# A change to a kernel

A Trainium2 kernel in Tile. Each change is traced through the code before it is run; then its result is given, and at the end why.

## The inputs

From the reference program:

~~~python
D_MODEL = 1024
BATCH = 1
SEQ = 256
DEPTH = 1
CHUNK = 64
D_CONV = D_MODEL
CONV_WIDTH = 31
D_SGU = D_MODEL
SGU_BLOCK = 128
SGU_GROUPS = 8
SGU_GROUP_DIM = D_SGU // SGU_GROUPS
D_IN = 2 * D_CONV + 2 * D_SGU + 2 * D_MODEL
SPLITS = (D_CONV, 2 * D_CONV, 2 * D_CONV + 2 * D_SGU, 2 * D_CONV + 2 * D_SGU + D_MODEL)
N_EXPERTS = 32
TOP_K = 4
D_EXPERT = D_MODEL
SWIGLU_LIMIT = 7.0
SWIGLU_ALPHA = 1.702
MOE_BLOCK = 128
LN_EPS = 1e-5
DEEPNORM_ALPHA = float((2 * DEPTH) ** 0.25)
DEEPNORM_BETA = float((8 * DEPTH) ** -0.25)
DEPTH_2 = 2
N_MIXERS = 2
N_POOL_LAYERS = (DEPTH_2 + 1) // 2
N_GDN_LAYERS = DEPTH_2 // 2
PLE_DIM = 256
D_FF = 4 * D_MODEL
POOL_WINDOWS = (2, 4, 8, 16)
N_POOL_GROUPS = len(POOL_WINDOWS)
POOL_GROUP = D_MODEL // N_POOL_GROUPS
GDN_HEADS = 8
GDN_HEAD_DIM = 128
GDN_KEY_DIM = GDN_HEADS * GDN_HEAD_DIM
GDN_VAL_DIM = GDN_HEADS * GDN_HEAD_DIM
GDN_CONV_DIM = 2 * GDN_KEY_DIM + GDN_VAL_DIM
CONV_WIDTH_2 = 4
RMS_EPS = 1e-6
L2_EPS = 1e-6
def setup_inputs(seed=0):
    out = dict(first_inputs(seed))
    for name, value in second_inputs(seed + 1).items():
        if name != "x":
            out[name + "_2"] = value
    return out
def setup_inputs(seed=0):
    import zlib
    import numpy as np
    out = dict(_drawn_inputs(seed))
    spreads = {}
    factors = {'b_mod': 4.473,
     'b_in': 8.0,
     'conv_b': 8.0,
     'ln_a_g': 8.0,
     'ln_a_b': 33.121,
     'b_a': 23.851,
     'ln_v_g': 8.0,
     'ln_v_b': 38.342,
     'b_s': 7.676,
     'b_b': 25.721,
     'b_out': 8.0,
     'b_router': 22.125,
     'b_gu': 8.0,
     'b_dn': 8.0,
     'post2_b': 3.048,
     'pool_b_2': 4.198,
     'gdn_norm_w_2': 25.824,
     'ple_gate_b_2': 8.0}
    for name, (base, spread) in spreads.items():
        noise = np.random.default_rng([zlib.crc32(name.encode()), seed]).standard_normal(out[name].shape)
        drawn = base * np.exp(spread * noise) if base else spread * noise
        out[name] = __import__('jax').numpy.asarray(drawn.astype(out[name].dtype))
    for name, factor in factors.items():
        out[name] = (out[name] * factor).astype(out[name].dtype)
    return out
~~~

## The kernel

This version passes the check below. Parts that the changes do not touch are left out, as marked.

~~~python
from contextlib import ExitStack, nullcontext
from itertools import chain, cycle
import concourse.bass as bass
import concourse.tile as tile
from concourse import mybir
from concourse.bass import ds
from concourse._compat import with_exitstack
F32 = mybir.dt.float32
F32R = mybir.dt.float32r
I32 = mybir.dt.int32
U32 = mybir.dt.uint32
AF = mybir.ActivationFunctionType
OP = mybir.AluOpType
AX = mybir.AxisListType
PSUM = bass.MemoryType.PSUM
T = 256
D = 1024
KT = 8
# ... lines 19 to 21 left out
N_ALL = 31
# ... lines 23 to 33 left out
NO = 3
# ... lines 35 to 40 left out
def dram(ap, offset, steps):
    return bass.AP(tensor=ap.tensor, offset=ap.offset + offset, ap=steps)
def fin(g):
    for _ in g:
        pass
class K:
    def __init__(self, tc, ins, out, ctx, dbg=None):
# ... lines 48 to 51 left out
        self.wp = ctx.enter_context(tc.tile_pool(name="wp", bufs=6))
        self.s8p = ctx.enter_context(tc.tile_pool(name="s8p", bufs=7))
        self.ps = ctx.enter_context(tc.tile_pool(name="ps", bufs=1, space=PSUM))
# ... lines 55 to 59 left out
        return self.ps.tile(shape, F32, name=self.uid("pb"), tag="bank", bufs=4)
    def dbank(self, shape):
        return self.ps.tile(shape, F32, name=self.uid("pd"), tag="pgu", bufs=4)
    def t(self, pool, shape, dt=F32, tag=None, bufs=None):
        n = self.uid(tag or "t")
        kw = {}
        if bufs is not None:
            kw["bufs"] = bufs
        return pool.tile(shape, dt, name=n, tag=tag or n, **kw)
    def s8(self, shape, dt=F32):
        return self.s8p.tile(shape, dt, name=self.uid("a8"), tag="s8")
    def s4(self, shape, dt=F32):
        return self.s4p.tile(shape, dt, name=self.uid("a4"), tag="s4")
    def s2(self, shape, dt=F32):
        return self.s2p.tile(shape, dt, name=self.uid("a2"), tag="s2")
    def split2(self, src, shape):
        nc = self.nc
        h, l = self.s2(shape, F32R), self.s2(shape, F32R)
        self.copied = nc.scalar.copy(h, src).ins
        self.halved = nc.vector.tensor_tensor(l, src, h.bitcast(F32), op=OP.subtract).ins
        return h, l
# ... lines 81 to 127 left out
    def split(self, pool, src, shape, tag, bufs=1, eng="a"):
# ... lines 129 to 149 left out
    def fm_steps(self, ps, wh, wl, xh, xl, n=2):
# ... lines 151 to 157 left out
    def dense_fm(self, ap, base, C, c0, xh, xl, ahead=None):
        w = self.wload(ap, base, C, 0, KT, c0, 256) if ahead is None else None
        ps = self.dbank([128, 2, T])
        for f in range(2):
            ws = self.wsplit(w[:, :, f * 128:f * 128 + 128]) if ahead is None else ahead[f]
# ... lines 163 to 166 left out
        for (tt, h), acc in accs.items():
# ... lines 168 to 174 left out
    def dense_tm(self, ap, base, C, c0, xh, xl, bias=None, c0b=0, bank=None, late=False):
# ... lines 176 to 182 left out
        for kc in range(0, KT, 4):
            w = self.wload(ap, base, C, kc * 128, 4, c0, 512)
            for a in range(0, 4, 2):
                ws = self.wsplit(w[:, a:a + 2])
# ... lines 187 to 237 left out
        ps = self.bank([128, 512])
# ... lines 239 to 265 left out
    def _phase_a(self, st, keep):
        nc, tc, i = self.nc, self.tc, self.i
        pa = self.pa = st.enter_context(tc.tile_pool(name="pa", bufs=1))
        self.hl = st.enter_context(tc.tile_pool(name="hla", bufs=3))
# ... lines 270 to 276 left out
        for tt in range(TT):
# ... lines 278 to 296 left out
        for tt in range(TT):
# ... lines 298 to 300 left out
        hh = self.s8([128, KT, T], F32R)
# ... lines 302 to 309 left out
        W = 6 * D
# ... lines 311 to 326 left out
        for j in range(4):
            pg, pv = self.dbank([128, 2, T]), self.dbank([128, 2, T])
# ... lines 329 to 361 left out
        for tt in range(TT):
# ... lines 363 to 368 left out
        ws = self.s4([128, 8, 128], F32)
# ... lines 370 to 420 left out
        for o, c0 in ((gb, 5), (ga, 4)):
            for j in range(4):
                p = self.dense_fm(i["w_in"], 0, W, c0 * D + j * 256, hh, hl)
                for f in range(2):
                    k = 2 * j + f
                    gate = nc.scalar.activation(o[:, k], p[:, f], AF.Sigmoid,
                                                bias=b_in[:, c0 * 8 + k:c0 * 8 + k + 1]).ins
# ... lines 428 to 440 left out
        for tt in range(TT):
# ... lines 442 to 448 left out
        for tt, pss in enumerate(rows):
# ... lines 450 to 454 left out
        ah = self.s8([128, KT, T], F32R)
        al = self.s8([128, KT, T], F32R)
# ... lines 457 to 492 left out
        keep.update(x1=x1, h2h=h2h, h2l=h2l)
# ... lines 494 to 500 left out
        s2 = []
        for tt in range(TT):
# ... lines 503 to 510 left out
        for tt in range(TT):
# ... lines 512 to 532 left out
        for tt in range(TT):
# ... lines 534 to 538 left out
    def route_consts(self):
        nc, i, c, E = self.nc, self.i, self.const, 32
        N = E
# ... lines 542 to 548 left out
        for cap in (128, 64, 32):
# ... lines 550 to 558 left out
        self.lg = self.t(c, [128, TT, E], F32, "lg")
# ... lines 560 to 568 left out
    def top4(self, pl, tt):
        nc, sm, N = self.nc, self.sm, 32
        br = self.rt[1]
        lg, W, M = self.lg[:, tt], self.W[:, tt], self.M[:, tt]
        nc.vector.tensor_tensor(lg, pl, br, op=OP.add)
# ... lines 574 to 588 left out
        nc.scalar.activation(ex, m8[:, 0:4], AF.Exp, bias=nm, accum_out=es)
# ... lines 590 to 594 left out
    def route(self, pb, p1, first):
        nc, sm = self.nc, self.sm
        E = N = 32
        wr, br, iota1, pcol = self.rt
        lg, W, M = self.lg, self.W, self.M
        iotaE = self.iotaE
        self.show("lg", lg)
        self.show("Wt", W)
        for tt in range(TT):
            pp = self.bank([128, N])
            if tt:
                nc.tensor.matmul(pp, self.ones, M[:, 0], start=True, stop=False)
            nc.tensor.matmul(pp, self.upper, M[:, tt], start=tt == 0, stop=True)
            nc.vector.scalar_tensor_tensor(p1[:, tt], pp, 1.0, M[:, tt], op0=OP.add, op1=OP.mult)
        pc = self.bank([N, E + 32])
        for tt in range(TT):
            nc.tensor.matmul(pc[:, :E], self.ones[:, :N], M[:, tt, :E], start=tt == 0, stop=tt == 1)
        for tt in range(TT):
# ... lines 613 to 615 left out
        nc.vector.scalar_tensor_tensor(key, pc[:, :E], 32.0, iotaE[:N, :E], op0=OP.mult, op1=OP.subtract)
# ... lines 617 to 620 left out
        nc.vector.scalar_tensor_tensor(kc, cc, 32.0, pcol, op0=OP.mult, op1=OP.subtract)
# ... lines 622 to 626 left out
        PP = self.t(pb, [N, 2, E], F32, "PP")
# ... lines 628 to 632 left out
        fin(first)
        pT = self.t(pb, [N, 2, T], F32, "pTr")
        tab = self.t(pb, [128, 4, TT, E], F32, "tab")
        def permute(z, pos, less=None):
            pr = self.bank([128, 2, TT, E])
            for tt in range(TT):
                for q in range(2):
                    x = pT[:, 1] if q else pos
# ... lines 641 to 645 left out
        def by_rank():
# ... lines 647 to 650 left out
            nc.vector.tensor_copy(pT, ptp)
            permute(0, pT[:, 0])
        def leftovers():
# ... lines 654 to 676 left out
            pos = self.s4([N, T])
            nc.vector.tensor_scalar(pos, pT[:, 0], base, None, op0=OP.subtract)
            less = self.s4([N, 128])
# ... lines 680 to 686 left out
        return pT, PP, eid, tab, by_rank, leftovers
    def onehot(self, oh, ow, pos, wt, r, cap, tts=range(TT)):
        nc = self.nc
        for tt in tts:
            nc.vector.tensor_scalar(oh[:, tt], self.iotas[128][:, :cap], pos[:, tt, r:r + 1], None, op0=OP.is_equal)
            nc.vector.tensor_scalar(ow[:, tt], self.iotas[128 if cap == 96 else cap], pos[:, tt, r:r + 1], wt[:, tt, r:r + 1],
# ... lines 693 to 703 left out
    def gathered(self, o, ps, k):
        self.nc.scalar.activation(o, ps, AF.Identity, bias=self.mod[:, 24 + k:25 + k], scale=self.mod[:, 32 + k:33 + k])
    def ex_gu(self, x, e, xe, off, cap):
        nc = self.nc
        n = cap // 32
        x["pg"] = pg = [self.ps.tile([128, 512], F32, name=self.uid("pgu"), tag="pgu", bufs=4) for _ in range(n)]
        for k in range(KT):
# ... lines 711 to 720 left out
            if k == 4 and x.get("n"):
                self.mid = ld.ins
            if k == 6 and x.get("n") == 0:
                x["dn"] = [self.dn_load(self.s8([128, 2, D]), e, 0)]
            if k == 7 and x.get("n") == 0:
                half = [self.dn_half(e, 6), self.dn_half(e, 7)]
                x["dn"] += [self.dn_load(self.s8([128, 2, D]), e, c) for c in (1, 2)] + [half]
                self.mid = self.ld
            for q in range(n if cap == 96 else 1):
                for c in range(4):
                    sl = slice(off, off + cap)
                    if n == 4:
                        o = pg[c]
                    elif n == 2:
                        o = pg[c % 2][64 * (c // 2):64 * (c // 2) + 64]
                    else:
                        o, sl = pg[q][32 * c:32 * c + 32], slice(off + 32 * q, off + 32 * q + 32)
                    nc.tensor.matmul(o, xe[:, k, sl], w[c], start=k == 0, stop=k == KT - 1, skip_group_check=True)
            yield
    def ex_evict(self, x, cap):
        pg = x["pg"]
        n = len(pg)
        x["gs"] = gs = self.s8([128, n * 512]) if n > 2 else self.s4([128, n * 512])
        for c in range(n):
            self.nc.scalar.copy(gs[:, c * 512:c * 512 + 512], pg[c])
    def ex_act(self, x, cap, bg):
        nc, pb, gs = self.nc, self.pb, x["gs"]
        x["act"] = act = self.s4([128, KT, cap])
        nb = len(x["pg"])
        for b in range(nb):
            pt = self.bank([128, 512])
            if cap == 128:
                for f in range(2):
                    for a in range(2):
                        nc.tensor.transpose(pt[:, (2 * f + a) * 128:(2 * f + a) * 128 + 128],
                                            gs[:, a * D + (2 * b + f) * 128:a * D + (2 * b + f) * 128 + 128], self.ident)
            else:
                for f in range(4):
                    nc.tensor.transpose(pt[:, f * 128:f * 128 + 128], gs[:, (4 * b + f) * 128:(4 * b + f) * 128 + 128],
                                        self.ident)
            quads = cap in (32, 96)
            if quads:
                sh = [128, 2, 4, 32]
                p = pt.rearrange("p (q a g c) -> p a g q c", q=4, a=2, g=2)
                bias = lambda a: bg[:, 8 * a:8 * a + 8].rearrange("p (g q) -> p g q", g=2)[:, :, :, None].to_broadcast(sh)
                av = act.rearrange("p (g q) c -> p g q c", g=2)[:, :, :, 32 * b:32 * b + 32]
            else:
                nf = 256 // cap
                sh = [128, nf, cap]
                p = pt.rearrange("p (f a c) -> p a f c", f=nf, a=2)
                bias = lambda a: bg[:, 8 * a + nf * b:8 * a + nf * b + nf, None].to_broadcast(sh)
                av = act[:, nf * b:nf * b + nf]
            g = self.t(pb, sh, F32, "eg", bufs=2)
            u = self.t(pb, sh, F32, "eu", bufs=2)
            s = self.t(pb, sh, F32, "esg", bufs=2)
            flat = lambda t: t.rearrange("p a b c -> p (a b c)" if quads else "p a b -> p (a b)")
            nc.vector.tensor_tensor(g, p[:, 0], bias(0), op=OP.add)
            nc.vector.tensor_tensor(u, p[:, 1], bias(1), op=OP.add)
            nc.vector.tensor_scalar(flat(g), flat(g), 7.0, None, op0=OP.min)
            nc.scalar.activation(flat(s), flat(g), AF.Sigmoid, scale=1.702)
            nc.vector.tensor_scalar(flat(u), flat(u), 7.0, -7.0, op0=OP.min, op1=OP.max)
            nc.vector.scalar_tensor_tensor(flat(u), flat(u), 1.0, flat(g), op0=OP.add, op1=OP.mult)
            nc.vector.tensor_tensor(av, u, s, op=OP.mult)
            yield
    def dn_load(self, w, e, c):
        self.ld = self.nc.sync.dma_start(w, self.i["w_dn"][0, ds(e, 1), c * 256:c * 256 + 256, :]
                               .rearrange("o (a p) f -> p (o a) f", p=128)).ins
        return [w[:, a] for a in range(2)]
    def dn_half(self, e, k):
        w = self.s4([128, D])
        self.nc.sync.dma_start(w, self.i["w_dn"][0, ds(e, 1), k * 128:k * 128 + 128, :].rearrange("o p f -> (o p) f"))
        return w
    def ex_down(self, x, e, cap):
        nc, act = self.nc, x["act"]
        x["pd"] = pd = [self.bank([128, 512]) for _ in range(2 if cap > 64 else 1)]
        for c in range(4):
            w = x["dn"].pop(0) if x.get("dn") else self.dn_load(self.t(next(self.wpools), [128, 2, D], F32, "w"), e, c)
            for a in range(2):
                k = 2 * c + a
                for h in range(2):
                    if cap > 64:
                        o, first, last = pd[h][:cap], k == 0, k == KT - 1
                    elif cap == 64:
                        o, first, last = pd[0][64 * h:64 * h + 64], k == 0, k == KT - 1
                    else:
                        j = 2 * h + a
                        o, first, last = pd[0][32 * j:32 * j + 32], c == 0, c == 3
                    nc.tensor.matmul(o, act[:, k], w[a][:, h * 512:h * 512 + 512], start=first, stop=last,
                                     skip_group_check=True)
            yield
    def ex_scatter(self, x, cap, ow):
        nc, pd = self.nc, x["pd"]
        y = self.s4([128, len(pd) * 512])
        for h, p in enumerate(pd):
            s5 = slice(h * 512, h * 512 + 512)
            rows = slice(0, max(cap, 96) if cap > 64 else 128)
            nc.vector.tensor_tensor(y[rows, s5], p[rows], self.g2[rows, s5] if cap > 64 else self.g2p, op=OP.mult)
        st = self.bank([128, T])
        for tt in range(TT):
            nc.tensor.transpose(st[:, tt * 128:tt * 128 + 128], ow[:, tt], self.ident)
        S = self.t(self.pb, [128, T], F32, "S", bufs=2)
        nc.scalar.copy(S, st)
        yield
        for tt in range(TT):
            for h in range(2):
                po = self.bank([128, 512])
                if cap > 64:
                    p, c0 = slice(0, cap), h * 512
                else:
                    p, c0 = slice(64 * h, 64 * h + 64), 0
                nc.tensor.matmul(po, S[p, tt * 128:tt * 128 + 128], y[p, c0:c0 + 512], start=True, stop=True)
                yt = self.ytok[:, tt, h * 512:h * 512 + 512]
                nc.vector.tensor_tensor(yt, po, yt, op=OP.add)
            yield
    def phase_b(self, keep):
        with ExitStack() as st:
            self.s4p = st.enter_context(self.tc.tile_pool(name="s4b", bufs=5))
            self._phase_b(st, keep)
    def _phase_b(self, st, keep):
        nc, tc, i = self.nc, self.tc, self.i
        E = 32
        pb = self.pb = st.enter_context(tc.tile_pool(name="pb", bufs=1))
        wx = st.enter_context(tc.tile_pool(name="wx", bufs=1))
        self.wpools = cycle([self.wp] * 6 + [wx])
        c4 = lambda: self.s4cp.tile([128, D], F32, name=self.uid("a4"), tag="s4")
        self.early = {(0, KT - 1): [c4, c4], (1, 0): [c4, lambda: self.t(self.pre, [128, D], F32, "lg")]}
        self.h2h, self.h2l = keep["h2h"], keep["h2l"]
# ... lines 848 to 855 left out
        for r, cap in order[1:]:
            if sum(c for _, c in cur) + cap > XC:
# ... lines 858 to 861 left out
        def fetch(u, pos, wt, nxt):
            if u == 1:
                for _ in range(FB):
# ... lines 865 to 869 left out
            for r, cap in units[u]:
                ow = self.t(pb, [128, TT, 128], F32, "ow", bufs=3)
                self.onehot(oh[:, :, off:off + cap], ow, pos, wt, r, cap)
                nxt.append((r, cap, xe, off, ow))
# ... lines 874 to 878 left out
        def first():
# ... lines 880 to 882 left out
            ow = self.t(pb, [128, TT, 128], F32, "ow", bufs=3)
            nxt.append((r, cap, xe, 0, ow))
            ps = [self.bank([128, 4, cap]) for _ in range(2)]
            for tt in range(TT):
                self.onehot(oh[:, :, :cap], ow, p1, self.W, 0, cap, [tt])
# ... lines 888 to 895 left out
        pT, PP, eid, tab, by_rank, leftovers = self.route(pb, p1, first())
        def weave(main, *fills, per=1):
            fills = list(fills)
            for _ in main:
                for _ in range(per):
                    while fills:
                        if next(fills[0], self) is not self:
                            break
                        fills.pop(0)
            for f in fills:
                for _ in f:
                    pass
        bgu = self.s8([E, 2 * D])
        nc.gpsimd.dma_start(bgu, i["b_gu"][0])
        bcol = self.t(pb, [128, 16, E], F32, "bcol")
        bdn = self.s4([E, D])
        nc.gpsimd.dma_start(bdn, i["b_dn"][0])
        ytok = self.ytok = keep["x1"]
        self.g2 = keep["g2"]
        self.g2p = self.t(pb, [128, 512], F32, "g2p")
        def biases():
# ... lines 917 to 921 left out
            nc.vector.tensor_copy(bcol, pbk)
            for h in range(2):
                nc.vector.tensor_copy(self.g2p[64 * h:64 * h + 64], self.g2[64 * h:64 * h + 64, h * 512:h * 512 + 512])
        def start():
            for tt in range(TT):
                for h in range(2):
                    po = self.bank([128, 512])
                    nc.tensor.matmul(po, pT[:E, 1, tt * 128:tt * 128 + 128], bdn[:, h * 512:h * 512 + 512],
# ... lines 930 to 938 left out
        pend, prev, old, left, pre = [start()] + [iter(())] * NO + [others()], None, None, N_ALL, self.pre_c(keep)
        late = []
        for u in range(len(units)):
            items = nxt
            for n, (r, cap, xe, off, ow) in enumerate(items):
                if 2 < left <= NPRE:
                    next(pre, None)
                left -= 1
# ... lines 947 to 950 left out
                x = {"n": N_ALL - 1 - left}
                fills = []
                if prev:
                    fills = [self.ex_act(prev[0], prev[2], prev[4])]
                    if old:
                        fills.insert(0, self.ex_scatter(old[0], old[2], old[3]))
                    else:
                        fills.insert(0, biases())
                    if pend:
                        fills.append(pend.pop(0))
                if n == 0 and u + 1 < len(units):
                    nxt = []
                    pend2 = fetch(u + 1, tab[:, 0], tab[:, 1], nxt)
                    if u:
                        next(pend2)
                    else:
                        fills, pend2 = [pend2], None
                else:
                    pend2 = None
                per = 2 if late else 1
                fills = late[:1] + fills + late[1:]
                late = []
                weave(self.ex_gu(x, e, xe, off, cap), *fills, per=per)
                self.ex_evict(x, cap)
# ... lines 975 to 987 stand in the diff
        self.ple_half(keep["ple_w"], 0)
        n = nc.values_load(self.n_over[0:1, 0:1], min_val=0, max_val=E - 1)
        with tc.For_i(0, n, 1):
            e = nc.sync.value_load(eid[0:1, 1, 0:1], min_val=0, max_val=E - 1)
            bst = self.s4([16, 128])
            nc.sync.dma_start(bst, i["b_gu"][0, ds(e, 1), :].rearrange("o (f p) -> (o f) p", p=128))
            pbt = self.bank([128, 16])
            nc.tensor.transpose(pbt, bst, self.ident[:16, :16])
            bc1 = self.t(pb, [128, 16], F32, "bc1")
            nc.vector.tensor_copy(bc1, pbt)
            oh = self.t(pb, [128, TT, XC], F32R, "oh", bufs=1)
            xe = self.t(pb, [128, KT, XC], F32, "xe", bufs=2)
            ow = self.t(pb, [128, TT, 128], F32, "ow", bufs=3)
            self.onehot(oh[:, :, :128], ow, tab[:, 2], tab[:, 3], 0, 128)
            fin(self.gather(xe, oh, 128))
            x = {}
            fin(self.ex_gu(x, e, xe, 0, 128))
            self.ex_evict(x, 128)
            fin(self.ex_act(x, 128, bc1))
            fin(self.ex_down(x, e, 128))
            fin(self.ex_scatter(x, 128, ow))
            t2 = self.s4([128, 2, TT, E])
# ... lines 1010 to 1015 left out
    def ln_row(self, x, rr, grow, eps=LN_EPS):
# ... lines 1017 to 1024 left out
        nc.vector.scalar_tensor_tensor(x, rr, mv[:, 0:1], grow, op0=OP.subtract, op1=OP.mult)
        nc.scalar.activation(x, x, AF.Copy, scale=r)
    def ln_sum(self, x, rr, sums, grow, brow, junk=None, c=None, acc=None, out=None, behind=None):
# ... lines 1028 to 1033 left out
        self.squared = nc.scalar.activation(junk, rr, AF.Square, bias=nm, accum_out=ss).ins
        with self.after(behind):
            self.centred = nc.vector.scalar_tensor_tensor(c, rr, nm, grow, op0=OP.add, op1=OP.mult).ins
        r = self.rsqrt(ss, 1, LN_EPS, 1.0 / D)
        for s in [slice(0, D)] if out is None else [slice(0, 512), slice(512, D)]:
# ... lines 1039 to 1042 left out
            self.normed = nc.vector.scalar_tensor_tensor(x[:, s], c[:, s], r, brow[:, s], op0=OP.mult, op1=OP.add, **kw).ins
            if out is not None:
                out(s)
    def flip(self, x, tt, xh, xl):
        nc = self.nc
        sl = slice(tt * 128, tt * 128 + 128)
        for k in range(0, KT, 4):
            ps = self.bank([128, 4, 128])
            for a in range(4):
                self.flipped = nc.tensor.transpose(ps[:, a], x[:, tt, (k + a) * 128:(k + a + 1) * 128], self.ident).ins
            kk = slice(k, k + 4)
            nc.scalar.copy(xh[:, kk, sl], ps)
            nc.vector.tensor_tensor(xl[:, kk, sl], ps, xh[:, kk, sl].bitcast(F32), op=OP.subtract)
    def after(self, ins):
        return self.tc.issue_after(ins) if ins is not None else nullcontext()
    def ln_both(self, x, total, grow, brow, beside=None):
        xh, xl = self.s8([128, KT, T], F32R), self.s8([128, KT, T], F32R)
        self.centred = None
        for tt in range(TT):
# ... lines 1062 to 1069 left out
    def ple_load(self, l):
        p = self.s4([128, TT, 256])
        self.nc.gpsimd.dma_start(p, dram(self.i["p_2"], l * T * 256, [[256, 128], [256 * 128, TT], [1, 256]]))
# ... lines 1073 to 1075 left out
        ps = self.bank([128, 2, T])
# ... lines 1077 to 1080 left out
    def ple_proj(self, o, p, w):
# ... lines 1082 to 1088 left out
        for tt, s5, pb in accs:
            nc.scalar.copy(o[:, tt, s5], pb)
    def ple_half(self, w, k):
        self.nc.sync.dma_start(w, dram(self.i["ple_proj_2"], k * 128 * D, [[D, 128], [1, D]]))
    def ple_w(self, l):
        return self.wload(self.i["ple_proj_2"], l * 256 * D, D, 0, 2, 0, D)
    def mlp_ple(self, l, x, xh, xl, pp, first=None, hook=None):
        nc, i = self.nc, self.i
        gb = self.rowcast(i["ple_gate_b_2"][l:l + 1], D)
        def gate():
            for h in range(2):
                s5 = slice(h * 512, h * 512 + 512)
                pss = self.dense_tm(i["ple_gate_w_2"], l * D * D, D, h * 512, xh, xl, bank=self.dbank)
                for tt in range(TT):
                    sg = self.s2([128, 512])
                    nc.vector.tensor_tensor(sg, pss[tt], gb[:, s5], op=OP.add)
                    nc.scalar.activation(sg, sg, AF.Sigmoid)
                    nc.vector.tensor_tensor(pp[:, tt, s5], pp[:, tt, s5], sg, op=OP.mult)
                    nc.vector.scalar_tensor_tensor(pp[:, tt, s5], x[:, tt, s5], ALPHA2, pp[:, tt, s5],
# ... lines 1108 to 1111 left out
        def up(j):
            ps = self.dense_fm(i["mlp_w1_2"], l * D * F, F, j * 256, xh, xl, first if j == 0 else None)
            r = self.s2([128, 2, T])
            nc.scalar.activation(r, ps, AF.Relu)
            nc.vector.tensor_tensor(r, r, r, op=OP.mult)
            return self.split2(r, [128, 2, T])
        def down(j, hh, hl):
            w = self.wload(i["mlp_w2_2"], l * F * D, D, j * 256, 2, 0, D)
            ws = [self.wsplit(w[:, k:k + 1]) for k in range(2)]
            for part in (((0, 0), (0, 1), (1, 0), (1, 1)),) if j < NJ - 1 else (((0, 0), (0, 1)), ((1, 0), (1, 1))):
                for k in range(2):
                    self.mm_tm({p: accs[p] for p in part}, hh, hl, *ws[k], k, 1, j == 0 and k == 0,
                               j == NJ - 1 and k == 1)
        prev = up(0)
        for j in range(1, NJ):
            cur = up(j)
            down(j - 1, *prev)
            prev = cur
# ... lines 1130 to 1133 left out
        down(NJ - 1, *prev)
        def total(tt):
            sums = self.t(self.sm, [128, 2], F32, "lnq")
            for h in range(2):
                s5 = slice(h * 512, h * 512 + 512)
                nc.vector.scalar_tensor_tensor(pp[:, tt, s5], accs[tt, h], 1.0, pp[:, tt, s5], op0=OP.mult, op1=OP.add,
                                               accum_out=sums[:, h:h + 1])
            return sums
        return pp, total
    def pre_c(self, keep):
        nc, i = self.nc, self.i
        c4 = lambda: self.s4cp.tile([128, D], F32, name=self.uid("a4"), tag="s4")
        srcs = ("pool_scale_2", "post2_g", "ln_gain_2", "ln_bias_2")
        rows, pb = self.s4([4, D]), self.s4([1, D])
        for n, name in enumerate(srcs):
            nc.gpsimd.dma_start(rows[n:n + 1], dram(i[name], 0, [[D, 1], [1, D]]))
        psr, pg, bias, lg, lb = c4(), c4(), c4(), self.t(self.pre, [128, D], F32, "lg"), self.t(self.pre, [128, D], F32, "lb")
        nc.gpsimd.dma_start(bias[0:1], dram(i["pool_b_2"], 0, [[D, 1], [1, D]]))
        nc.gpsimd.dma_start(pb, dram(i["post2_b"], 0, [[D, 1], [1, D]]))
        for n, o in enumerate((psr, pg, lg, lb)):
            for h in range(2):
                s5 = slice(h * 512, h * 512 + 512)
                pt = self.bank([128, 512])
                nc.tensor.matmul(pt, self.ident[:4, n:n + 1].to_broadcast([4, 128]), rows[:, s5], start=True, stop=True)
                nc.scalar.copy(o[:, s5], pt)
        nc.vector.tensor_tensor(bias[0:1], bias[0:1], rows[0:1], op=OP.mult)
        nc.vector.scalar_tensor_tensor(bias[0:1], pb, ALPHA2, bias[0:1], op0=OP.mult, op1=OP.add)
        yield
        PT = self.s8([128, 4, 384])
        d = self.s4([128, 2, T], I32)
        nc.gpsimd.iota(d[:, 0], pattern=[[1, T]], base=0, channel_multiplier=-1)
        nc.gpsimd.iota(d[:, 1], pattern=[[1, T]], base=1, channel_multiplier=0)
        m = self.s4([128, 4, T])
        df, rc = m[:, 2], m[:, 3]
        nc.vector.tensor_copy(df, d[:, 0])
        for g in range(4):
            n = 2 << g
            own = PT[:, g, 256:384]
            nc.vector.tensor_scalar(m[:, 0], df, 0.0, None, op0=OP.is_ge)
            nc.vector.scalar_tensor_tensor(m[:, 1], df, float(n), m[:, 0], op0=OP.is_lt, op1=OP.mult)
            nc.vector.tensor_scalar(rc[:, :n], d[:, 1, :n], float(n), None, op0=OP.min)
            nc.vector.reciprocal(rc[:, :n], rc[:, :n])
            nc.vector.scalar_tensor_tensor(own, m[:, 1, :128], 1.0 / n, self.ident, op0=OP.mult, op1=OP.subtract)
            nc.vector.tensor_scalar(PT[:, g, 128:T], m[:, 1, 128:], 1.0 / n, None, op0=OP.mult)
            nc.vector.tensor_copy(PT[:, g, n:128], own[:, n:])
# ... lines 1179 to 1207 stand in the diff
            for a in range(4):
                c = 4 * h + a
                cs, g = slice(c * 128, c * 128 + 128), c // 2
                if tt == 0:
                    nc.tensor.matmul(pp[:, a], r[:, 0, cs], PT[:, g, :128], start=True, stop=True)
# ... lines 1213 to 1229 stand in the diff
        pp = self.s8([128, TT, D])
        ple = self.ple_proj(pp, keep["p0"], pw)
        next(ple)
        sums = [self.t(self.sm, [128, 2], F32, "lnq") for tt in range(TT)]
        s1, junk = self.t(self.sm, [128, 2], F32, "lnq"), self.t(self.s2p, [128, D], F32, "lnj", bufs=1)
        for h in range(2):
            s5 = slice(h * 512, h * 512 + 512)
            nc.scalar.activation(junk[:, s5], r[:, 1, s5], AF.Identity, accum_out=s1[:, h:h + 1])
        self.ln_row(r[:, 0], r[:, 0], keep["post2"])
        sp = [pooled(0, h) for h in range(2)]
# ... lines 1240 to 1250 stand in the diff
        self.ln_sum(rr[:, 1], rr[:, 1], sums[1], *keep["ln00"])
        self.flip(rr, 1, xh, xl)
        return rr, xh, xl, pp
    def gdn_small(self):
        nc, i, c = self.nc, self.i, self.const
        C = 4112
        sm = self.small = {n: self.t(c, s, F32, n) for n, s in
                           (("wba", [128, KT, 16]), ("dtb", [128, 8]), ("ea", [128, 8]), ("norm", [128, 1]))}
        nc.gpsimd.dma_start(sm["wba"], dram(i["gdn_w_in_2"], 4096, [[C, 128], [128 * C, KT], [1, 16]]))
        nc.gpsimd.dma_start(sm["dtb"], dram(i["gdn_dt_bias_2"], 0, [[0, 128], [1, 8]]))
        nc.gpsimd.dma_start(sm["ea"], dram(i["gdn_a_log_2"], 0, [[0, 128], [1, 8]]))
        nc.gpsimd.dma_start(sm["norm"], dram(i["gdn_norm_w_2"], 0, [[1, 128], [1, 1]]))
        for n in ("wbah", "wbal"):
            sm[n] = self.t(c, [128, KT, 16], F32R, n)
        nc.scalar.copy(sm["wbah"], sm["wba"])
        nc.vector.tensor_tensor(sm["wbal"], sm["wba"], sm["wbah"].bitcast(F32), op=OP.subtract)
        sm["conv"] = self.columns(c, None, "conv", [i["gdn_conv_2"].rearrange("o k (c p) -> (o k c) p", p=128)])
    def gdn_consts(self):
        nc, c, tmp = self.nc, self.const, lambda: self.s4([128, 128], I32)
        jp = tmp()
        nc.gpsimd.iota(jp, pattern=[[1, 128]], base=0, channel_multiplier=0)
# ... lines 1272 to 1288 left out
    def gdn_gates(self, pc, xh, xl, out):
        nc, i = self.nc, self.i
        H = 8
        wh, wl, dtb, ea = (self.small[n] for n in ("wbah", "wbal", "dtb", "ea"))
        pl = self.bank([16, T])
        for k in range(KT):
            nc.tensor.matmul(pl, wh[:, k], xh[:, k], start=k == 0, stop=False)
            nc.tensor.matmul(pl, wh[:, k], xl[:, k], start=False, stop=False)
            nc.tensor.matmul(pl, wl[:, k], xh[:, k], start=False, stop=k == KT - 1)
        lt = self.t(pc, [16, T], F32, "lt")
        nc.scalar.copy(lt, pl)
        yield
        pt = self.bank([128, TT, 16])
        for tt in range(TT):
# ... lines 1303 to 1310 left out
        nc.scalar.activation(ax, ax, AF.Ln, bias=1.0)
# ... lines 1312 to 1317 left out
        pg = self.bank([128, 3, 16])
        nc.tensor.matmul(pg[:, 0], self.uinc, gf, start=True, stop=True)
        for c in range(2):
            nc.tensor.matmul(pg[:, 1 + c], self.chs[:, c], gf, start=True, stop=True)
        S = lambda n: self.t(pc, [128, 16], F32, n)
        gc, eg, ed, be = S("gc"), S("geg"), S("ged"), S("gbe")
        nc.vector.tensor_copy(gc, pg[:, 0])
# ... lines 1325 to 1327 left out
        for c in range(2):
            p = slice(64 * c, 64 * c + 64)
            nc.vector.tensor_tensor(ed[p], pg[p, 1 + c], gc[p], op=OP.subtract)
        nc.scalar.activation(ed, ed, AF.Exp)
        gl = self.t(pc, [128, 2, 16], F32, "ggl")
        nc.scalar.activation(gl, pg[:, 1:3], AF.Exp)
        nc.vector.tensor_tensor(be, beta, eg, op=OP.mult)
        DT, DTB = self.s8([128, 16, 128]), self.s8([128, 16, 128])
# ... lines 1336 to 1341 left out
        out.update(beta=beta, eg=eg, ed=ed, be=be, gl=gl, DT=DT, DTB=DTB)
        for q in range(4):
# ... lines 1344 to 1350 left out
            for j in range(4):
                nc.scalar.activation(d[:, j], pt[:, j], AF.Exp, bias=ngc[:, 4 * q + j:4 * q + j + 1])
            nc.vector.tensor_tensor(DTB[:, 4 * q:4 * q + 4], d, rowb(beta, 4 * q), op=OP.mult)
        yield
    def gdn_ops(self, J, bank):
        nc = self.nc
        sh = [128, J, 128]
        def flip(o, a):
# ... lines 1359 to 1361 left out
            if o is not None:
                nc.scalar.copy(o, pt)
# ... lines 1364 to 1369 left out
        def put(WQ, pt, w):
            for c in range(2):
                o = 64 * (c if w else 1 - c)
                nc.scalar.copy(WQ[:, :, c, o:o + 64], pt[:, :, 64 * c:64 * c + 64])
# ... lines 1374 to 1383 left out
    def gdn_front(self, qr, st, pg, xh, xl, conv, gt, feed, more=()):
# ... lines 1385 to 1388 left out
        tl = lambda n, bufs: self.t(pg, sh, F32, "g_" + n, bufs=bufs)
        def proj(which):
            ps = self.dbank([128, 2, T])
            y = self.t(pg, [128, 2, T], F32, "g_y", bufs=2)
# ... lines 1393 to 1409 left out
        def l2n(o, pt):
            scaled(o, pt, self.rsqrt(sumsq(pg, pt, "f"), J, 1e-6, tag="f"))
# ... lines 1412 to 1422 left out
        scaled(q, pt, self.rsqrt(sumsq(pg, pt, "f"), J, 1e-6 * 128.0, 128.0, tag="f"))
# ... lines 1424 to 1427 left out
        nc.vector.tensor_tensor(kb, k, bc(gt["be"]), op=OP.mult)
# ... lines 1429 to 1441 left out
        WQ = st["WQ"] = self.s4([128, J, 2, 128])
        put(WQ, flip(None, q), False)
        yield
    def gdn_back(self, hd, st, pg, o, gl):
# ... lines 1446 to 1449 left out
        tl = lambda n: self.t(pg, sh, F32, "g_" + n, bufs=2)
# ... lines 1451 to 1454 left out
        nc.vector.tensor_tensor(Tm, idb, flip(None, E), op=OP.subtract)
        nc.vector.tensor_tensor(U, idb, E, op=OP.subtract)
        nc.vector.tensor_tensor(E, AT, lm(1), op=OP.mult)
        yield
        for n in range(1, 6):
            nc.scalar.copy(P, pairs(E, Tm))
# ... lines 1461 to 1463 left out
            nc.vector.tensor_tensor(U, U, pairs(P, U), op=OP.subtract)
# ... lines 1465 to 1470 left out
        nc.scalar.copy(u, pairs(U, v))
        yield
        S = None
        for n in range(4):
# ... lines 1475 to 1477 left out
            if n:
                nc.tensor.matmul(p1, WQ[:, tt, c], S, start=True, stop=False, skip_group_check=True)
                vn = self.t(pg, [128, 128], F32, "g_vn", bufs=4)
                nc.vector.tensor_tensor(vn[vr], u[vr, tt], p1[vr], op=OP.subtract)
# ... lines 1482 to 1487 left out
            self.back_pe = nc.tensor.matmul(p1[orow], qk[vr, tt, vr], vn[vr], start=n == 0, stop=True,
                                            skip_group_check=True).ins
            if n < 3:
                S2 = self.t(pg, [128, 128], F32, "g_S", bufs=4)
# ... lines 1492 to 1494 left out
                else:
                    nc.scalar.copy(S2, p3)
                S = S2
            nc.scalar.copy(o[orow, tt], p1[orow])
            yield
        scaled(o, o, self.rsqrt(sumsq(pg, o, "b"), TT, 1e-6, 1.0 / 128))
# ... lines 1501 to 1503 left out
    def _gdn_layer(self, est, x, xh, xl, conv, normw, first):
        nc, tc, i = self.nc, self.tc, self.i
        pg = est.enter_context(self.tc.tile_pool(name="pg", bufs=1))
# ... lines 1507 to 1521 left out
        os = self.s8([128, 16, 128])
        zs = self.s8([128, KT, T])
# ... lines 1524 to 1528 left out
        def gated(h):
# ... lines 1530 to 1536 left out
            nc.scalar.copy(oh[:, h], zs[:, h])
            nc.vector.tensor_tensor(ol[:, h], zs[:, h], oh[:, h].bitcast(F32), op=OP.subtract)
        sts = [{} for _ in range(4)]
        front = lambda q, *more: self.gdn_front(q, sts[q], pg, xh, xl, conv, gt, feed, *more)
        def back(q):
            hs = [self.gdn_back(h, sts[q], pg, os[:, TT * h:TT * h + TT], gt["gl"]) for h in (2 * q, 2 * q + 1)]
# ... lines 1543 to 1548 left out
        def drive(main, nm, fill, nf, skip=0):
            acc, live = 0, True
            for n, _ in enumerate(main):
# ... lines 1552 to 1555 left out
            for _ in fill:
# ... lines 1557 to 1561 left out
        def out(k0):
            w = self.wload(i["gdn_w_out_2"], 0, D, k0 * 128, 2, 0, D)
            ws = [self.wsplit(w[:, k:k + 1]) for k in range(2)]
            for part in [[(t, h)] for t in range(TT) for h in range(2)] if k0 < 6 else [[(t, 0), (t, 1)] for t in range(TT)]:
                for k in range(2):
                    self.mm_tm({p: accs[p] for p in part}, oh, ol, *ws[k], k0 + k, 1, k0 + k == 0, k0 + k == 7)
                yield
        fin = lambda *gs: [None for g in gs for _ in g]
        f = front(0, zproj(0))
        for n, _ in enumerate(self.gdn_gates(pg, xh, xl, gt)):
            for _ in range(GS[n]):
                next(f)
        for _ in range(FE):
# ... lines 1575 to 1578 left out
        oh = self.s8([128, KT, T], F32R)
        ol = self.s8([128, KT, T], F32R)
        fin(heads(range(6)))
        accs = {}
        def last():
            accs.update({(tt, h): self.dbank([128, 512]) for tt in range(TT) for h in range(2)})
            for k0 in (0, 2):
                yield from out(k0)
            for _ in range(NP):
# ... lines 1588 to 1590 left out
        with tc.issue_after(self.back_pe):
            fin(rest)
        fin(heads((6, 7)), out(6))
        rr = self.s8([128, TT, D])
# ... lines 1595 to 1604 left out
    def phase_c0(self, keep):
        nc = self.nc
        self.s4p = self.s4cp
        with self.tc.tile_pool(name="hlc", bufs=3) as self.hl, self.tc.tile_pool(name="s2a", bufs=10) as self.s2p:
            x, xh, xl, pp = self.pool_layer(keep["x1"], keep)
# ... lines 1610 to 1612 left out
            ahead = keep["ahead"] = []
            rr, total = self.mlp_ple(0, x, xh, xl, pp, hook=lambda: ahead.extend(
# ... lines 1615 to 1617 left out
            keep["x"] = self.ln_both(rr, total, *self.lnrow(0, 1))
            self.show("xb0", keep["x"][0])
    def phase_c1(self, keep):
        with ExitStack() as st:
            self.s4p = self.s4cp
            self._phase_c1(st, keep["ahead"], *keep["x"])
    def _phase_c1(self, st, ahead, x, xh, xl):
        nc, tc, i = self.nc, self.tc, self.i
        self.hl = st.enter_context(tc.tile_pool(name="hld", bufs=3))
        rr, total = self.gdn_layer(x, xh, xl, self.small["conv"], self.small["norm"], ahead)
        with tc.tile_pool(name="s2b", bufs=12) as self.s2p:
            p, w = self.ple_load(1), self.ple_w(1)
            pp, hl, ws = self.s8([128, TT, D]), [], []
            def beside(tt):
                if tt == 0:
                    hl.extend(self.split2(self.ple_in(p), [128, 2, T]))
                    ws.extend(self.wsplit(w[:, k:k + 1]) for k in range(2))
                accs = {(tt, h): self.dbank([128, 512]) for h in range(2)}
                for k in range(2):
                    self.mm_tm(accs, *hl, *ws[k], k, 1, k == 0, k == 1)
# ... lines 1638 to 1651 left out
def first_and_second_block_kernel(ctx, tc, ins, out):
    k = K(tc, ins, out, ctx)
    keep = {}
    k.phase_a(keep)
    k.s4cp = ctx.enter_context(tc.tile_pool(name="s4c", bufs=3))
    with tc.tile_pool(name="pre", bufs=1) as k.pre:
# ... lines 1658 to 1665 left out
def kernel(**inputs):
# ... lines 1667 to 1670 left out
    arrays, ins = {}, {}
    for name in _INS:
        a = np.ascontiguousarray(inputs[name])
        arrays[f"in_{name}_dram"] = a
        ins[name] = nc.dram_tensor(f"in_{name}_dram", a.shape, mybir.dt.from_np(a.dtype), kind="ExternalInput").ap()
# ... lines 1676 to 1680 left out
~~~

## The check

Each version is built for the chip and then run in the instruction-level simulator with its race detector on. The run must end, and the outputs must be finite and agree with the reference within bounds. A version can fail by a data race, a semaphore race, a deadlock, NaN or inf, wrong values, a read of memory that it has not written, or a refusal by the build. The simulator fills memory that was never written with NaN and refuses most reads of bytes that still belong to an earlier tile. Tile gives a tile its slot at its first write; tiles of one tag take their slots in the order in which the code first writes them, while other ready work may be reordered; a deadlock over slots is found when the kernel is built.

## Change 1, to the kernel above

~~~diff
--- before.py
+++ after.py
@@ -975,13 +975,11 @@
                 if prev and not old:
                     late = [self.ex_down(prev[0], prev[1], prev[2])] + ([pend2] if pend2 else [])
                 elif prev:
-                    weave(self.ex_down(prev[0], prev[1], prev[2]), *([pend2] if pend2 else []))
+                    weave(self.ex_down(prev[0], prev[1], prev[2]),
+                          *([pend2] if pend2 else [] if left else [self.ex_act(x, cap, bcol[:, :, r])]))
                 old, prev = prev, (x, e, cap, ow, bcol[:, :, r])
-        if old:
-            fin(self.ex_scatter(old[0], old[2], old[3]))
-        x, e, cap, ow, bg = prev
-        fin(self.ex_act(x, cap, bg))
-        fin(self.ex_down(x, e, cap))
+        x, e, cap, ow, _ = prev
+        weave(self.ex_down(x, e, cap), self.ex_scatter(old[0], old[2], old[3]))
         fin(self.ex_scatter(x, cap, ow))
         fin(pre)
         keep["ple_w"] = self.t(self.pre, [128, D], F32, "plew")
@@ -1179,29 +1177,23 @@
             nc.vector.tensor_tensor(PT[:, g, :n], m[:, 1, :n], rc[:, :n], op=OP.mult)
             nc.vector.tensor_tensor(PT[:, g, :n], PT[:, g, :n], self.ident[:, :n], op=OP.subtract)
         yield
-        ws = [self.s4([128, 4, 256]) for h in range(2)]
-        for h in range(2):
-            nc.sync.dma_start(ws[h], dram(i["pool_w_2"], h * 4 * 256 * 128, [[256, 128], [256 * 128, 4], [1, 256]]))
+        w = self.t(self.wp, [128, KT, 256], F32, "w")
+        nc.sync.dma_start(w, dram(i["pool_w_2"], 0, [[256, 128], [256 * 128, KT], [1, 256]]))
         p = self.s4([128, TT, 256])
         nc.sync.dma_start(p, dram(i["p_2"], 0, [[256, 128], [256 * 128, TT], [1, 256]]))
-        wh, wl = self.s8([128, KT, 256], F32R), self.s8([128, KT, 256], F32R)
         for h in range(2):
-            w = ws[h]
-            w4 = w.rearrange("p (g k) d -> p g k d", k=2)
+            w4 = w[:, 4 * h:4 * h + 4].rearrange("p (g k) d -> p g k d", k=2)
             nc.vector.tensor_tensor(w4, w4, psr[:, h * 512:h * 512 + 512].rearrange("p (g d) -> p g d", g=2)[:, :, None, :]
                                     .to_broadcast([128, 2, 2, 256]), op=OP.mult)
-            hh = wh[:, 4 * h:4 * h + 4]
-            nc.scalar.copy(hh, w)
-            nc.vector.tensor_tensor(wl[:, 4 * h:4 * h + 4], w, hh.bitcast(F32), op=OP.subtract)
         pT = self.t(self.pre, [128, 2, T], F32, "pT")
         nc.scalar.copy(pT, self.ple_in(p))
-        keep.update(p0=pT, post2=pg, pool_b=bias, ln00=(lg, lb), pool_w=(wh, wl), PT=PT)
+        keep.update(p0=pT, post2=pg, pool_b=bias, ln00=(lg, lb), pool_w=w, PT=PT)
         yield
     def pool_layer(self, r, keep):
         nc, i = self.nc, self.i
         pw = keep["ple_w"], self.t(self.wp, [128, 2, D], F32, "w")[:, 0]
         self.ple_half(pw[1], 1)
-        (wh, wl), PT, bias = keep["pool_w"], keep["PT"], keep["pool_b"]
+        w, PT, bias = keep["pool_w"], keep["PT"], keep["pool_b"]
         rr, xh, xl = self.s8([128, TT, D]), self.s8([128, KT, T], F32R), self.s8([128, KT, T], F32R)
         def pooled(tt, h):
             pp = self.bank([128, 4, 128])
@@ -1213,17 +1205,20 @@
                 else:
                     nc.tensor.matmul(pp[:, a], r[:, 0, cs], PT[:, g, 128:T], start=True, stop=False)
                     nc.tensor.matmul(pp[:, a], r[:, 1, cs], PT[:, g, T:], start=False, stop=True)
-            return self.split2(pp, [128, 4, 128])
-        def mixed(tt, h, ah, al):
+            a = self.s2([128, 4, 128])
+            if h:
+                self.halved = nc.vector.tensor_copy(a, pp).ins
+            else:
+                self.copied = nc.scalar.copy(a, pp).ins
+            return a
+        def mixed(tt, h, av):
             ps = self.bank([128, 2, 256])
             for q in range(2):
                 g = 2 * h + q
                 nc.tensor.matmul(ps[:, q], self.ones[0:1], bias[0:1, g * 256:g * 256 + 256], start=True, stop=False)
                 for a in (2 * q, 2 * q + 1):
                     k = 4 * h + a
-                    nc.tensor.matmul(ps[:, q], ah[:, a], wh[:, k], start=False, stop=False)
-                    nc.tensor.matmul(ps[:, q], al[:, a], wh[:, k], start=False, stop=False)
-                    nc.tensor.matmul(ps[:, q], ah[:, a], wl[:, k], start=False, stop=a == 2 * q + 1)
+                    nc.tensor.matmul(ps[:, q], av[:, a], w[:, k], start=False, stop=a == 2 * q + 1)
             s5 = slice(h * 512, h * 512 + 512)
             nc.vector.scalar_tensor_tensor(rr[:, tt, s5], r[:, tt, s5], ALPHA2, ps.rearrange("p a b -> p (a b)"),
                                            op0=OP.mult, op1=OP.add, accum_out=sums[tt][:, h:h + 1])
@@ -1240,11 +1235,11 @@
         self.ln_sum(r[:, 1], r[:, 1], s1, keep["post2"], None, behind=self.normed)
         self.lo_after, self.hi_after = self.halved, self.copied
         for h in range(2):
-            mixed(0, h, *sp[h])
+            mixed(0, h, sp[h])
         sp = [pooled(1, h) for h in range(2)]
         self.ln_sum(rr[:, 0], rr[:, 0], sums[0], *keep["ln00"])
         for h in range(2):
-            mixed(1, h, *sp[h])
+            mixed(1, h, sp[h])
         self.flip(rr, 0, xh, xl)
         with self.after(self.flipped):
             fin(ple)
~~~

### Trace

1. The diff, hunk by hunk.
- Hunk 1: the last expert's `ex_act` becomes a fill of `ex_down(prev)` when `left` is 0. `ex_scatter(old)` becomes a fill of the last `ex_down`. Touched: PSUM tag "bank" (4 slots), pool s4b (5 slots), `bcol`, `ytok`.
- Hunk 2: `ws`, `wh`, `wl` go. One F32 tile `w`, [128, 8, 256], comes from `self.wp`, tag "w" (6 slots), is scaled in place by `psr` and kept as `pool_w`.
- Hunk 3: `pooled` evacuates `pp` by one copy into an s2 tile. `mixed` issues one F32 matmul per k instead of three F32R ones. `self.halved` and `self.copied` get new owners.
- Hunk 4: the calls pass `sp[h]` without unpacking.

2. When the new fill fires. `left` starts at `N_ALL` = 31 and `left -= 1` comes before the body, so trip 0 sees 30, trip 15 sees 15, trip 30 sees 0. The fill needs `pend2` to be None; `pend2` is set only under `n == 0 and u + 1 < len(units)`, false in the last unit. That the units hold 31 items rests on `order`, left out; `x = {"n": N_ALL - 1 - left}` and `FB`-independent numbering 0..30 agree with it. `x["gs"]` and `x["pg"]` come from `self.ex_evict(x, cap)` just before. So `x["act"]` exists when the tail's `ex_down` reads it. `old` is set from trip 1 on, so dropping `if old` is harmless.

3. Tag "bank" in the first weave, `ex_down(prev)` with `ex_act(x)`. The capacities of the last ranks come from `order`, left out, so both sizes are counted. `pd` holds 1 slot (cap up to 64) or 2. After c = 0 yields, `ex_act` takes `pt`, writes it by transposes, and `g`, `u` read it on VectorE. `nb` = cap/32 is at most 4, one `pt` per yield. Can a `pt` wait for a slot held by `pd`, whose reader `ex_scatter` comes later? Each `pt` is freed by its own two adds, which depend on the transposes, `bcol` and a slot each for `g` and `u`. With 2 slots held, 2 remain to rotate. No cycle forms.

4. Tag "bank" in the second weave. `pd` of old (call it P) is still unread when `ex_down(x)` first writes its own `pd` (Q). Then the fill runs: `y` reads P and frees it, `st` is written, `S` copies it, then four `po` follow, each freed by `tensor_tensor(yt, po, yt)`. Worst case: P 2 + Q 2 = 4 slots, and `st` needs a fifth. Does `st` wait for ever? The multiply `y[rows, s5] = p * g2` needs only P's finished matmuls and an s4 slot, and stands before `st` in the code, so P is freed and `st` proceeds. With cap 32: P 1, Q 1, `st` 1, a spare one. Live during the `po` trips: Q plus up to two more.

5. Pool s4b, 5 slots. First weave: act(prev), gs(x) if n is at most 2, act(x): 3. The `y` of the earlier scatter is released by its own `po` matmuls. `next(pre)` runs only for `2 < left`, so the third segment of `pre_c`, with `p`, runs in `fin(pre)` or earlier and frees its s4 tiles itself; it now takes one s4 tile instead of three. `bdn` is read by `start()`, long done. Second weave: act(x), y(old), then y(x). The count stays under 5.

6. Are two groups open in one bank? The Trainium skill, "PSUM — Partial Sum Buffer", states that a first matmul clears the written bits of its whole bank on the quadrants it writes, and a 4-byte transpose into an open bank would matter likewise. `pt`, `st` and `po` are separate tiles from `pd`, each in its own bank, so interleaving them between `start=first` and `stop=last` leaves `pd` intact. In `mixed`, q = 0 finishes its bias matmul and both a before q = 1 starts, so the second `start=True` clears bits of a finished group only. `ytok` is added to in the order old, then x, as before.

7. Tag "w" in `wp`, 6 slots. The new `w` is 8 × 256 × 4 = 8192 bytes per partition, equal to `[128, 2, D]` F32 under the same tag, so the slot does not grow. It is held from `pre_c` until `mixed(1, 1)`. What else uses the tag meanwhile? In the printed lines, `ex_down` takes one tile per c, read by matmuls in the same step, and `pool_layer` takes `pw[1]`. `NPRE` is left out; if the third segment runs inside the expert loop, experts rotate through 5 slots plus `wx`, and each tile is freed by its own matmuls, since Tile allocates from the free pool. The `For_i` body takes "w" tiles the same way, with `w` live across it as `wh` and `wl` were. `wload` is left out. Two s8 slots are freed, which eases that tag.

8. The DMA. Steps `[[256,128],[256*128,8],[1,256]]` give `w[p,k,d]` = element k·32768 + p·256 + d. The old half h, index k', had offset h·4·32768 + k'·32768, the same with k = 4h + k'. The last element is 7·32768 + 127·256 + 255 = 262143, the same end as before. Source and destination are F32 on the sync queue, so no cast.

9. The scaling. `w[:, 4h:4h+4]` is contiguous within the row; as "p g k d" it is [128, 2, 2, 256]. For h = 1, g = 0 covers k = 4, 5, pool group 2, scaled by `psr[:, 512:768]`. In `mixed`, h = 1, q = 0 gives g = 2 and a = 0, 1, k = 4, 5: a match. Both inputs start at partition 0. The in-place multiply follows the DMA and precedes the matmuls through tile dependencies.

10. Operands in `mixed`. `av[:, a]` is [128, 128] F32 stationary, `w[:, k]` is [128, 256] F32 moving, the output 256 columns of fp32 within one bank. The Trainium skill, "TensorE: Matmul & The Clock Gate", allows a moving operand up to 128×512 for every dtype. Plain F32 products replace the split ones without losing precision. `stop` still falls on a = 2q + 1. `a` is [128, 4, 128] F32, 2 KiB, the size `split2` used; ScalarE and VectorE may both read PSUM, and each `pp` now has one reader.

11. The order handles. After `pooled(0, 0)` and `pooled(0, 1)`, `self.copied` is a ScalarE instruction and `self.halved` a VectorE one, the same engines as in `split2`. `lo_after` and `hi_after` are used in `split`, which `wsplit` calls; those lines are left out. Both instructions are traced earlier than any later user, so the edges point backwards in code order and cannot close a cycle with data edges alone.

12. Weighing. No step reached a fault. The riskiest new access is `st` in the second weave, which may need a slot while P and Q are live; `nc.vector.tensor_tensor(y[rows, s5], p[rows], ...)` frees P first and closes it. Next comes the long-held "w" slot, closed by each `ex_down` tile being consumed in its own step. Remaining doubt lies in a slot deadlock through the left-out `order`, `NPRE` and `wload`. The version should pass.

Verdict before the run: it passes the check (chance of passing: 80 in 100).

### Result

The version deadlocked.

~~~text
DeadlockException: Deadlock detected!
Tile w1701_8772 (needed by I-8686, BassTileLoopBlock from kernel.py::988) is waiting for a slot of tag 'w' of pool 'wp' (bufs=6); only 1 of that tag's slots is held (by w1678_8657), but this control-flow block can't start until as many are free as its body uses.
Tile a42066_10939 (needed by I-10940, InstDMACopy from kernel.py::122) is waiting for a slot of tag 's4' of pool 's4c' (bufs=3); all of that tag's slots are held by a41499_7832, a41500_7833, a41806_9164.
If the tiles on a line above must be live at the same time, raise bufs= for their tag or give some of them another tag.
  line 1672, in kernel: with tile.TileContext(nc) as tc:
~~~

## Trying a fix

The message's first line is the root. The loop block, `tc.For_i(0, n, 1)`, cannot start because tag `w` of `wp` has one of its 6 slots held by w1678_8657, and the body's count must be free beforehand. That holder is likely `pre_c`'s new `w`, which change 1 took from `self.wp`; its readers, the `mixed` matmuls, stand after the loop. The body draws weights through `self.wpools`, six turns of `wp` to one of `wx`, so likely needs all 6. Step 7 let the body rotate through five. The `s4c` line likely follows: work after the loop keeps 3 slots waiting. The kept weights need storage outside `wp`. Tag `s8` held `wh` and `wl` across this loop, so one F32 tile fits there. `pw[1]` is taken after the loop; `ple_w` uses `self.pre`.

~~~diff
--- before.py
+++ after.py
@@ -1178,5 +1178,5 @@
             nc.vector.tensor_tensor(PT[:, g, :n], PT[:, g, :n], self.ident[:, :n], op=OP.subtract)
         yield
-        w = self.t(self.wp, [128, KT, 256], F32, "w")
+        w = self.s8([128, KT, 256])
         nc.sync.dma_start(w, dram(i["pool_w_2"], 0, [[256, 128], [256 * 128, KT], [1, 256]]))
         p = self.s4([128, TT, 256])
~~~

No tile of tag `w` then lives across the loop, so all 6 slots can come free. The new `s8` tile is 8 × 256 × 4 = 8192 bytes per partition, the size `wh` had. It replaces two such tiles, so the 7-slot tag carries one fewer across the loop and through `pool_layer`. The remaining risk is a fault hidden behind the deadlock: an `s4` or bank shortage in the new weaves, or values from the F32 `mixed`. Neither looks likely. Chance of passing: 88 in 100.

The patched version passed the check.

The run confirms that w1678_8657 was the kept weights: moving that one tile lets the loop start. It does not single out the `s4c` line, and nothing ran on a chip. The patch cures the fault and gives up no part of the change. A tag of its own in `self.pre` is another place, if space allows. "its readers, the `mixed` matmuls": the scaling in `pre_c` reads `w` before the loop. The body's need rests partly on left-out lines.

## Why change 1 failed

The deciding rule comes from the build's message: a control-flow block reserves its slots as a whole before it starts, so a tile still to be read after the block must leave enough of the tag free. A body with its tag refused at one slot held needs every slot. Before the change, no printed line kept a tile of tag "w" across the loop; the pool weights crossed it in another tag.

On a chip. The build stops while the instructions are being ordered, so no program exists and nothing reaches a chip.

The trace in hindsight. Step 7 reached the place and closed it wrongly: "The `For_i` body takes "w" tiles the same way, with `w` live across it as `wh` and `wl` were." It assumed that a loop body rotates through whatever slots are free, as unrolled code does, and it leaned on `wh` and `wl`, which sat in tag "s8" of `s8p`, not in "w". The printed `bufs=6` of `wp`, `cycle([self.wp] * 6 + [wx])` and the body's calls to `ex_gu` and `ex_down` called for a count of the body's "w" tiles against 5 free slots. The printed `ex_down` gives at most 4; the rest comes from left-out lines, so the danger could be seen but not fully counted. Step 12 repeated the false closure and ranked `st` as the riskiest access, but that code stands in the patched version, which passed. Step 2 also credits `x["pg"]` to `ex_evict`: `ex_gu` sets it and `ex_evict` only reads it, a slip without effect here.

To carry over. When a change leaves a tile live across a control-flow block, such as `tc.For_i`, in a tag that the block's body also uses, count the slots of that tag the body needs against `bufs` minus the tiles held across the block.
